# Rework of the start-up phase: uneven first weight pieces, start-up DMA queues and scheduling keys, warm-up transposes on TensorE, planner costs for GpSimd

A Trainium2 kernel in Tile, reviewed for correctness before it was run.

## The reference

~~~python
import math
import jax, jax.numpy as jnp
from jax import lax
import numpy as np
D_MODEL = 1024
BATCH = 1
SEQ = 256
DEPTH = 2
MEM_LEN = 256
D_FF = 2816
CONV_D = D_MODEL
CONV_K = 31
N_HEADS = 8
HEAD_DIM = 64
V_DIM = 2 * HEAD_DIM
QK_D = N_HEADS * 2 * HEAD_DIM
ATTN_D = N_HEADS * V_DIM
Q_BLOCK = 128
N_BUCKETS = 32
MAX_DISTANCE = 128
POOL_WINDOWS = (2, 4, 8, 16)
POOL_GROUPS = len(POOL_WINDOWS)
POOL_D = D_MODEL
POOL_GD = POOL_D // POOL_GROUPS
X_HEADS = 4
X_HEAD_DIM = D_MODEL // X_HEADS
X_D = X_HEADS * X_HEAD_DIM
N_BRANCH = 3
SPLITS = (2 * CONV_D,
          2 * CONV_D + QK_D,
          2 * CONV_D + 2 * QK_D,
          2 * CONV_D + 2 * QK_D + ATTN_D,
          2 * CONV_D + 2 * QK_D + ATTN_D + POOL_D)
IN_COLS = SPLITS[-1] + N_BRANCH * D_MODEL
RMS_EPS = 1e-6
LN_EPS = 1e-5
NEG_INF = -1e30
kernel_name = "hybrid_conv_diffattn_pool_macaron_trunk"
def rms_norm(x, g):
    xf = x.astype(jnp.float32)
    y = xf * lax.rsqrt(jnp.mean(xf * xf, axis=-1, keepdims=True) + RMS_EPS)
    return (y * g.astype(jnp.float32)).astype(x.dtype)
def layer_norm(x, g, b):
    xf = x.astype(jnp.float32)
    mu = jnp.mean(xf, axis=-1, keepdims=True)
    xc = xf - mu
    y = xc * lax.rsqrt(jnp.mean(xc * xc, axis=-1, keepdims=True) + LN_EPS)
    return (y * g.astype(jnp.float32) + b.astype(jnp.float32)).astype(x.dtype)
def swiglu(h, w1, w3, w2):
    return (jax.nn.silu(h @ w1) * (h @ w3)) @ w2
def t5_bucket(n):
    n = jnp.maximum(n, 0)
    max_exact = N_BUCKETS // 2
    nf = jnp.maximum(n, 1).astype(jnp.float32)
    large = max_exact + (jnp.log(nf / max_exact) / math.log(MAX_DISTANCE / max_exact)
                         * (N_BUCKETS - max_exact)).astype(jnp.int32)
    large = jnp.minimum(large, N_BUCKETS - 1)
    return jnp.where(n < max_exact, n, large)
def conv_branch(u, w_dw, b_dw, ln_g, ln_b, w_pw):
    a, gt = jnp.split(u, 2, axis=-1)
    z = a * jax.nn.sigmoid(gt)
    z = lax.conv_general_dilated(z, w_dw[:, None, :], window_strides=(1,),
                                 padding=((CONV_K - 1, 0),),
                                 dimension_numbers=('NWC', 'WIO', 'NWC'),
                                 feature_group_count=CONV_D) + b_dw
    z = jax.nn.silu(layer_norm(z, ln_g, ln_b))
    return z @ w_pw
def diff_attention(q, k, v, lam, lam_init, subln_g, rel_bias):
    B, S = q.shape[0], q.shape[1]
    lamf = lam.astype(jnp.float32)
    lam_full = (jnp.exp(jnp.sum(lamf[0] * lamf[1])) - jnp.exp(jnp.sum(lamf[2] * lamf[3])) + lam_init)
    scale = HEAD_DIM ** -0.5
    n_blocks = S // Q_BLOCK
    k_pos = jnp.arange(S)
    qb = q.reshape(B, n_blocks, Q_BLOCK, N_HEADS, 2, HEAD_DIM).transpose(1, 0, 2, 3, 4, 5)
    def block(args):
        i, qi = args
        q_pos = i * Q_BLOCK + jnp.arange(Q_BLOCK)
        rel = q_pos[:, None] - k_pos[None, :]
        bias = rel_bias.astype(jnp.float32)[t5_bucket(rel)]
        logits = jnp.einsum('bqhmd,bkhmd->bhmqk', qi, k).astype(jnp.float32) * scale
        logits = logits + bias.transpose(2, 0, 1)[None, :, None]
        logits = jnp.where((rel >= 0)[None, None, None], logits, NEG_INF)
        p = jax.nn.softmax(logits, axis=-1)
        p = p[:, :, 0] - lam_full * p[:, :, 1]
        return jnp.einsum('bhqk,bkhv->bqhv', p.astype(v.dtype), v)
    out = lax.map(block, (jnp.arange(n_blocks), qb))
    out = out.transpose(1, 0, 2, 3, 4).reshape(B, S, N_HEADS, V_DIM)
    out = rms_norm(out, subln_g) * (1.0 - lam_init)
    return out.reshape(B, S, ATTN_D)
def pool_branch(u, w_grp, scale, w_o):
    B, S = u.shape[0], u.shape[1]
    uf = u.astype(jnp.float32).reshape(B, S, POOL_GROUPS, POOL_GD)
    cz = jnp.pad(jnp.cumsum(uf, axis=1), ((0, 0), (1, 0), (0, 0), (0, 0)))
    t = jnp.arange(S)
    outs = []
    for g, w in enumerate(POOL_WINDOWS):
        c = cz[:, :, g]
        prev = jnp.pad(c, ((0, 0), (w - 1, 0), (0, 0)))[:, :S]
        cnt = jnp.minimum(t + 1, w).astype(jnp.float32)[None, :, None]
        outs.append((c[:, 1:] - prev) / cnt)
    pooled = (jnp.stack(outs, axis=2) - uf).astype(u.dtype)
    y = jnp.einsum('bsgc,gcd->bsgd', pooled, w_grp).reshape(B, S, POOL_D) * scale
    return y @ w_o
def cross_attention(h, mem_n, wq, wkv, wo):
    B, S = h.shape[0], h.shape[1]
    M = mem_n.shape[1]
    q = (h @ wq).reshape(B, S, X_HEADS, X_HEAD_DIM)
    k, v = jnp.split(mem_n @ wkv, 2, axis=-1)
    k = k.reshape(B, M, X_HEADS, X_HEAD_DIM)
    v = v.reshape(B, M, X_HEADS, X_HEAD_DIM)
    logits = jnp.einsum('bshd,bmhd->bhsm', q, k).astype(jnp.float32) * (X_HEAD_DIM ** -0.5)
    p = jax.nn.softmax(logits, axis=-1)
    o = jnp.einsum('bhsm,bmhd->bshd', p.astype(v.dtype), v).reshape(B, S, X_D)
    return o @ wo
def mixer_block(h, w_in, conv_dw, conv_dw_b, conv_ln_g, conv_ln_b, conv_pw,
                lam, lam_init, subln_g, attn_o, rel_bias, pool_w, pool_scale, pool_o, w_out):
    B, S = h.shape[0], h.shape[1]
    u = h @ w_in
    u_conv, q, k, v, u_pool, gates = jnp.split(u, SPLITS, axis=-1)
    y_conv = conv_branch(u_conv, conv_dw, conv_dw_b, conv_ln_g, conv_ln_b, conv_pw)
    q = q.reshape(B, S, N_HEADS, 2, HEAD_DIM)
    k = k.reshape(B, S, N_HEADS, 2, HEAD_DIM)
    v = v.reshape(B, S, N_HEADS, V_DIM)
    y_attn = diff_attention(q, k, v, lam, lam_init, subln_g, rel_bias) @ attn_o
    y_pool = pool_branch(u_pool, pool_w, pool_scale, pool_o)
    g = jax.nn.sigmoid(gates.reshape(B, S, N_BRANCH, D_MODEL))
    merged = g[:, :, 0] * y_conv + g[:, :, 1] * y_attn + g[:, :, 2] * y_pool
    return merged @ w_out
def setup_inputs(seed: int = 0) -> dict:
    key = jax.random.key(seed)
    ks = jax.random.split(key, 24)
    f32 = jnp.float32
    def nrm(k, shape, scale):
        return jax.random.normal(k, shape, f32) * scale
    L = DEPTH
    return {
        "x": nrm(ks[0], (BATCH, SEQ, D_MODEL), 1.0),
        "mem": nrm(ks[1], (BATCH, MEM_LEN, D_MODEL), 1.0),
        "norm_g": 1.0 + nrm(ks[2], (L, 8, D_MODEL), 0.05),
        "ffn_w1": nrm(ks[3], (L, 2, D_MODEL, D_FF), D_MODEL ** -0.5),
        "ffn_w3": nrm(ks[4], (L, 2, D_MODEL, D_FF), D_MODEL ** -0.5),
        "ffn_w2": nrm(ks[5], (L, 2, D_FF, D_MODEL), D_FF ** -0.5),
        "w_in": nrm(ks[6], (L, D_MODEL, IN_COLS), D_MODEL ** -0.5),
        "conv_dw": nrm(ks[7], (L, CONV_K, CONV_D), CONV_K ** -0.5),
        "conv_dw_b": nrm(ks[8], (L, CONV_D), 0.02),
        "conv_ln_g": 1.0 + nrm(ks[9], (L, CONV_D), 0.05),
        "conv_ln_b": nrm(ks[10], (L, CONV_D), 0.02),
        "conv_pw": nrm(ks[11], (L, CONV_D, D_MODEL), CONV_D ** -0.5),
        "attn_lam": nrm(ks[12], (L, 4, HEAD_DIM), 0.1),
        "attn_subln": 1.0 + nrm(ks[13], (L, V_DIM), 0.05),
        "attn_o": nrm(ks[14], (L, ATTN_D, D_MODEL), ATTN_D ** -0.5),
        "rel_bias": nrm(ks[15], (N_BUCKETS, N_HEADS), 0.5),
        "pool_w": nrm(ks[16], (L, POOL_GROUPS, POOL_GD, POOL_GD), POOL_GD ** -0.5),
        "pool_scale": 1.0 + nrm(ks[17], (L, POOL_D), 0.1),
        "pool_o": nrm(ks[18], (L, POOL_D, D_MODEL), POOL_D ** -0.5),
        "w_out": nrm(ks[19], (L, D_MODEL, D_MODEL), D_MODEL ** -0.5),
        "mem_norm": 1.0 + nrm(ks[20], (L, D_MODEL), 0.05),
        "xattn_q": nrm(ks[21], (L, D_MODEL, X_D), D_MODEL ** -0.5),
        "xattn_kv": nrm(ks[22], (L, D_MODEL, 2 * X_D), D_MODEL ** -0.5),
        "xattn_o": nrm(ks[23], (L, X_D, D_MODEL), X_D ** -0.5),
    }
def reference(x, mem, norm_g, ffn_w1, ffn_w3, ffn_w2, w_in, conv_dw, conv_dw_b, conv_ln_g, conv_ln_b,
              conv_pw, attn_lam, attn_subln, attn_o, rel_bias, pool_w, pool_scale, pool_o, w_out,
              mem_norm, xattn_q, xattn_kv, xattn_o):
    for l in range(DEPTH):
        ng = norm_g[l]
        lam_init = 0.8 - 0.6 * math.exp(-0.3 * l)
        h = rms_norm(x, ng[0])
        x = x + 0.5 * rms_norm(swiglu(h, ffn_w1[l, 0], ffn_w3[l, 0], ffn_w2[l, 0]), ng[1])
        h = rms_norm(x, ng[2])
        y = mixer_block(h, w_in[l], conv_dw[l], conv_dw_b[l], conv_ln_g[l], conv_ln_b[l], conv_pw[l],
                        attn_lam[l], lam_init, attn_subln[l], attn_o[l], rel_bias,
                        pool_w[l], pool_scale[l], pool_o[l], w_out[l])
        x = x + rms_norm(y, ng[3])
        h = rms_norm(x, ng[4])
        y = cross_attention(h, rms_norm(mem, mem_norm[l]), xattn_q[l], xattn_kv[l], xattn_o[l])
        x = x + rms_norm(y, ng[5])
        h = rms_norm(x, ng[6])
        x = x + 0.5 * rms_norm(swiglu(h, ffn_w1[l, 1], ffn_w3[l, 1], ffn_w2[l, 1]), ng[7])
    return x
_drawn_inputs = setup_inputs
def setup_inputs(seed=0):
    import zlib
    import numpy as np
    out = dict(_drawn_inputs(seed))
    spreads = {}
    factors = {'conv_dw_b': 2.911, 'conv_ln_b': 6.554, 'attn_lam': 3.0}
    for name, (base, spread) in spreads.items():
        noise = np.random.default_rng([zlib.crc32(name.encode()), seed]).standard_normal(out[name].shape)
        drawn = base * np.exp(spread * noise) if base else spread * noise
        out[name] = __import__('jax').numpy.asarray(drawn.astype(out[name].dtype))
    for name, factor in factors.items():
        out[name] = (out[name] * factor).astype(out[name].dtype)
    return out
~~~

## The kernel before

This version passed the check below.

Parts that the change does not touch are left out, as marked.

~~~python
import bisect
import math
from collections import deque
from contextlib import ExitStack
import concourse.bass as bass
import concourse.tile as tile
from concourse import mybir
from concourse._compat import with_exitstack
from concourse.masks import make_identity
F32 = mybir.dt.float32
F32R = mybir.dt.float32r
AF = mybir.ActivationFunctionType
ALU = mybir.AluOpType
AX = mybir.AxisListType
TABLE = {AF.Silu: 0, AF.Tanh: 1, AF.Exp: 1}
P = 128
D = 1024
T = 256
NB = D // P
NPAIR = NB // 2
DFF = 2816
LAYERS = 2
CONV_K = 31
HEADS = 8
XHEADS = 4
BUCKETS = 32
MAX_DIST = 128
WINDOWS = (2, 4, 8, 16)
EPS = 1e-6
LN_EPS = 1e-5
NEG = -1e30
CW = 256
WIDE = 512
PART_KB = 4
PE_KB = 0.65
CONV_SPAN = 200.0
TAP = lambda s: s % 2
PART_BUFS = 5
STAGE_BUFS = 5
AHEAD = 2
AHEAD_OF = 400
CROSS_LAT = 180.0
SAME_LAT = 125.0
DMA_LAT = 300.0
SLACK = 3.0
URGE = 15.0
PAIR_KEY = 2.5
WAIT_SHARE = 0.6
WAIT_DUE = 20.0
START_KEY = -13.0
HORIZON = 15.0
STRICT = ("wst", "whi", "wlo")
MM_BANKS = 4
AT_BANKS = 4
ACT_BUFS = 49
TMP_BUFS = 4
TAP_BUFS = 2
HELD_BUFS = 6
def bucket_ranges():
    import numpy as np
    n = np.arange(T, dtype=np.float32)
    half = BUCKETS // 2
    large = half + (np.log(np.maximum(n, 1) / np.float32(half)).astype(np.float32)
                    / np.float32(math.log(MAX_DIST / half))
                    * np.float32(BUCKETS - half)).astype(np.int32)
# ... lines 66 to 73 left out
def free_box(ap):
    dims = [tuple(d) for d in ap.ap]
    ps, pn = dims[0]
    span = 1 + sum(s * (n - 1) for s, n in dims[1:])
    if ps == 0:
        return 0, 1, ap.offset, ap.offset + span
# ... lines 80 to 90 left out
class Op:
    __slots__ = ("i", "q", "calls", "cost", "func", "dma", "deps", "succ", "key", "due", "tiles", "banks", "left",
                 "ready", "start", "end", "fixed")
    def __init__(self, i, q, key):
        self.i, self.q, self.key = i, q, key
        self.calls, self.cost, self.func, self.dma = [], 0.0, None, 0
        self.deps, self.succ, self.tiles, self.banks = {}, [], [], []
        self.ready, self.fixed = 0.0, False
class Queue:
    def __init__(self, plan, name, eng):
# ... lines 101 to 103 left out
class Plan:
    NAMES = ("PE", "DVE", "ACT", "POOL", "SP")
    def __init__(self, nc):
        self.nc = nc
        for name, attr in zip(self.NAMES, ("tensor", "vector", "scalar", "gpsimd", "sync")):
            setattr(self, attr, Queue(self, name, getattr(nc, attr)))
        self.ops, self.seen, self.tag, self.bufs = [], {}, {}, {}
        self.open = self.behind = None
        self.now, self.free_key = 0.0, False
    def tile(self, pool, tag, bufs, shape, dt):
        t = pool.tile(list(shape), dt, name=tag, tag=tag, bufs=bufs)
        self.tag[t.tensor.name] = tag
        self.bufs[tag] = bufs
        return t
    def begin(self):
        self.open = []
    def close(self, fixed=True):
        for op in self.open:
            op.fixed = fixed
        self.open = None
    def add(self, queue, fn, args, kw):
# ... lines 125 to 137 left out
        else:
            op = Op(len(self.ops), queue.name, math.inf if self.free_key else self.now)
            self.ops.append(op)
            if self.open is not None:
                self.open.append(op)
        if self.behind is not None:
            self.dep(op, self.behind, 0.0)
            self.behind = None
        op.calls.append((getattr(queue.eng, fn), args, kw))
        op.cost += self.price(op, queue.name, fn, outs, ins, args, kw)
        for r in ins:
            self.touch(op, r, False)
        for w in outs:
            self.touch(op, w, True)
        return op
    def touch(self, op, ap, write):
        name = ap.tensor.name
        space = str(ap.space)
        psum = bass.MemoryType.PSUM in space
        box = (0, 1, 0, 1) if bass.MemoryType.DRAM in space.upper() else free_box(ap)
        if psum and op.q == "PE":
            whole = (0, P, 0, 1 << 20)
        log = self.seen.setdefault(name, [])
        keep = []
        for o, b, w in log:
            if o is op:
                keep.append((o, b, w))
                continue
            same = o.q == op.q
            if psum and write and w and op.q == "PE" and same:
                self.dep(op, o, 0.0)
                keep.append((o, b, w))
                continue
            if (w or write) and meet(b, box):
                if o.dma:
                    lat = DMA_LAT
                elif same:
                    lat = 0.0 if (not w or op.q == "PE") else SAME_LAT
                else:
                    lat = CROSS_LAT
                self.dep(op, o, lat)
                if write and covers(box, b) and not (psum and op.q == "PE"):
                    continue
            keep.append((o, b, w))
        if not any(o is op and b == box and w == write for o, b, w in keep):
            keep.append((op, box, write))
        self.seen[name] = keep
        if name in self.tag and name not in op.tiles:
            op.tiles.append(name)
        if psum and name not in op.banks:
            op.banks.append(name)
    @staticmethod
    def dep(op, o, lat):
        op.deps[o.i] = max(op.deps.get(o.i, 0.0), lat)
    def price(self, op, q, fn, outs, ins, args, kw):
        out = outs[0]
        n = free_size(out)
        if fn == "dma_start":
            size = 4
            for d in out.ap:
                size *= d[1]
            op.dma = max(size, 1)
            return {"SP": 60.0, "ACT": 60.0, "POOL": 1000.0}[q]
        psum = any(bass.MemoryType.PSUM in str(a.space) for a in ins + outs)
        scal = sum(1 for a in ins if free_size(a) == 1 and n > 1)
        if q == "PE":
            if fn == "matmul" and kw["lhsT"].dtype == F32R:
                return (n + 32) / 2.4
            return max(n / (1.2 if fn == "transpose" else 0.6), 180.0 if n == 1 else 107.0) + 2.0
        if q == "DVE":
            if fn in ("tensor_scalar", "tensor_copy"):
                return 68.0 + (1.0417 if psum else 0.52) * n + 61.0 * scal
            if fn == "tensor_tensor_reduce":
                return 68.0 + 1.0417 * n
            if fn == "tensor_reduce":
                n = free_size(kw["in_"])
                return 68.0 + 1.0417 * n
            if fn == "scalar_tensor_tensor":
                return 68.0 + 1.0417 * n + 61.0 * scal
            return 68.0 + 1.0417 * n
        if q == "ACT":
            op.func = kw.get("func")
            return (51.0 if psum else 93.0) + 0.833 * n + 93.0 * min(scal, 1) + (93.0 if "accum_out" in kw else 0.0)
        if n <= 4:
            return 640.0
        return 150.0 + 2.1 * n
    def order(self):
        ops = self.ops
        for o in ops:
            for d in o.deps:
                ops[d].succ.append(o)
            o.left = len(o.deps)
            o.due = o.key
        for o in reversed(ops):
            if o.fixed:
                continue
            slack = SLACK if o.key == math.inf else 0.0
            for s in o.succ:
                o.due = min(o.due, s.due - (o.cost + o.dma / 360.0 + s.deps[o.i]) / 1e3 - slack)
        users, first = {}, {}
        for o in ops:
            for t in o.tiles:
                users[t] = users.get(t, 0) + 1
                first[t] = min(first.get(t, math.inf), o.due)
        waiting = {}
        for t, k in first.items():
            waiting.setdefault(self.tag[t], []).append((k, t))
        for w in waiting.values():
            w.sort()
        slots = {g: [0.0] * n for g, n in self.bufs.items()}
        got, last = set(), {}
        bank = {}
        free = {q: 0.0 for q in self.NAMES}
        avail = {q: [] for q in self.NAMES}
        hw = ring = head = 0.0
        table = None
        for o in ops:
            if not o.left:
                bisect.insort(avail[o.q], (o.due, o.i))
        done = []
        def earliest(o):
# ... lines 259 to 264 left out
            for x in o.tiles:
# ... lines 266 to 268 left out
                fr = slots[g]
                if not fr:
                    return None
                w = waiting[g]
                if w[0][1] != x and (g in STRICT or len(fr) < 2):
                    return None
                t = max(t, fr[0] if w[0][1] == x else fr[1])
            return t
        while len(done) < len(ops):
            best = None
            for q in self.NAMES:
                f = free[q]
                pick, soon = None, None
                for j, (_, i) in enumerate(avail[q]):
# ... lines 283 to 348 left out
    def emit(self, tc):
        done = self.order()
        E = mybir.EngineType
# ... lines 352 to 358 left out
class Trunk:
    def __init__(self, ctx, tc, ins, out):
        self.tc, self.real, self.a, self.out = tc, tc.nc, ins, out
        self.nc = Plan(tc.nc)
        pool = lambda name, bufs, **kw: ctx.enter_context(tc.tile_pool(name=name, bufs=bufs, **kw))
# ... lines 364 to 372 left out
        self.steps = []
        self.now = 0.0
        self.idle = []
    def t2k(self, dt=F32):
        return self.nc.tile(self.act, "t2k", ACT_BUFS, [P, 2, T], dt)
    def tmp(self, dt=F32):
        return self.nc.tile(self.tmpp, "tmp", TMP_BUFS, [P, 2, T], dt)
    def held(self, dt=F32):
        return self.nc.tile(self.heldp, "held", HELD_BUFS, [P, 2, T], dt)
    def mm_ps(self):
        return self.nc.tile(self.mmp, "mm", MM_BANKS, [P, 2, T], F32)
    def two_ps(self):
        return tuple(self.mm_ps()[:, 0, :] for _ in range(2))
    def at_ps(self, shape=(P, 2, T)):
        return self.nc.tile(self.atp, "at", AT_BANKS, shape, F32)
    def tiny(self, shape, bufs=20):
        return self.nc.tile(self.small, "tiny" + "x".join(map(str, shape[1:])), bufs, shape, F32)
    def spawn(self, gen, urgent=True):
        self.resume((gen, 0.0))
    def resume(self, job):
        gen, late = job
        outer = self.nc.now
        while True:
            self.nc.now = max(outer, self.now) + late
            try:
                wait = next(gen)
            except StopIteration:
                break
            if not callable(wait):
                late += wait
            elif not wait():
                self.idle.append((wait, (gen, 0.0)))
                break
        self.nc.now = outer
    def poll(self):
        again = True
        while again:
            again = False
            for i, (cond, job) in enumerate(self.idle):
                if cond():
                    del self.idle[i]
                    self.resume(job)
                    again = True
                    break
    def tick(self, dt):
        self.now += dt
        self.nc.now = self.now
        self.poll()
    def need(self, cond):
        self.poll()
        assert cond()
    def load_parts(self, spec, kbs):
        nc = self.nc
        nc.free_key = True
        srcs, nk = spec
        stages = []
        cols = sum(src.shape[2] for src in srcs)
        kbs = kbs * CW // cols
        view = lambda t, n: t.rearrange("p k c -> p (k c)").rearrange("p (k c) -> p k c", c=cols)[:, :n, :]
        for k0 in range(0, nk, kbs):
            n = min(kbs, nk - k0)
            st = view(nc.tile(self.wp, "wst", STAGE_BUFS, [P, PART_KB, CW], F32), n)
            c0 = 0
            for src in srcs:
                nc.sync.dma_start(out=st[:, :, c0:c0 + src.shape[2]], in_=src[:, k0:k0 + n, :])
                c0 += src.shape[2]
            stages.append(st)
        out = []
        for w in stages:
            n = w.shape[1]
            hi = view(nc.tile(self.wp, "whi", PART_BUFS, [P, PART_KB, CW], F32R), n)
            lo = view(nc.tile(self.wp, "wlo", PART_BUFS, [P, PART_KB, CW], F32R), n)
            nc.scalar.copy(hi, w)
            nc.vector.tensor_tensor(lo, w, hi.bitcast(F32), ALU.subtract)
            out += [(hi[:, i, :], lo[:, i, :]) for i in range(n)]
        nc.free_key = False
        return out
    @staticmethod
    def chunk(w, c0, k0=0, nk=NB, cols=CW):
        return ((w[k0 * P:(k0 + nk) * P, c0:c0 + cols].rearrange("(kb p) c -> p kb c", p=P),), nk)
    @staticmethod
    def beside(*chunks):
        return tuple(c[0][0] for c in chunks), chunks[0][1]
    def run(self):
        flat = [(i, c) for i, s in enumerate(self.steps) for c in s.chunks]
        loaded = {}
        ptr, used = 0, 0
        for i, s in enumerate(self.steps):
            used += len(s.chunks)
            while ptr < len(flat) and ptr < used + AHEAD:
                loaded.setdefault(flat[ptr][0], []).append(self.load_parts(flat[ptr][1], 2 if ptr < 2 else PART_KB))
                ptr += 1
            s.fn(loaded.pop(i, []))
    def step(self, chunks, fn):
        self.steps.append(Step(chunks, fn))
    def mm_fm(self, jobs, by_block=False, after_block=None, blocks=(0, 1)):
        nc = self.nc
        nk = max(len(j[1]) for j in jobs)
        if by_block:
            order = [(m, kb, j) for j in jobs for m in blocks for kb in range(nk)]
        else:
            order = [(m, kb, j) for kb in range(nk) for j in jobs for m in blocks]
        for m, kb, (ps, chunk, rhs, first, last) in order:
            n = len(chunk)
            if kb >= n:
                continue
            xh, xl = rhs[kb]
            wh, wl = (w[:, (m - blocks[0]) * P:(m - blocks[0] + 1) * P] for w in chunk[kb])
            self.tick(PE_KB / 2)
            nc.begin()
            for j, (l, r) in enumerate(((wh, xh), (wh, xl), (wl, xh))):
                pair = isinstance(ps, tuple)
                nc.tensor.matmul(ps[m] if pair else ps[:, m, :], lhsT=l, rhs=r,
                                 start=(first and kb == 0 and (pair or m == blocks[0]) and j == 0),
                                 stop=(last and kb == n - 1 and j == 2),
                                 skip_group_check=True)
            nc.close()
            if after_block and last and kb == n - 1:
                after_block(m)
    def mm_tm(self, ps, chunk, rows, first=True, last=True, late=0, after=None):
        nc = self.nc
        n = len(chunk)
        order = [(kb, t) for kb in range(n - late) for t in range(2)]
        order += [(kb, t) for t in range(2) for kb in range(n - late, n)]
        for kb, t in order:
            xh, xl = rows(kb, t)
            whi, wlo = chunk[kb]
            self.tick(PE_KB * whi.shape[-1] / WIDE)
            nc.begin()
            for j, (l, r) in enumerate(((xh, whi), (xl, whi), (xh, wlo))):
                nc.tensor.matmul(ps[t], lhsT=l, rhs=r, start=(first and kb == 0 and j == 0),
                                 stop=(last and kb == n - 1 and j == 2), skip_group_check=True)
            nc.close()
            if after and last and kb == n - 1:
                after(t)
    def tm_ps(self):
        return [self.mm_ps().rearrange("p a b -> p (a b)") for _ in range(2)]
    @staticmethod
    def rhs_of(xs, k0=0, n=NB):
        return [tuple(x[:, kb % 2, :] for x in xs[kb // 2]) for kb in range(k0, k0 + n)]
    @staticmethod
    def rows_of(xs):
# ... lines 515 to 519 left out
    def split_pair(self, src):
        return self.split(src, self.t2k(F32R), self.t2k(F32R))
    def split_scaled(self, src, cols, hi=None, lo=None, blocks=(0, 1)):
        nc = self.nc
        if hi is None:
            hi, lo = self.t2k(F32R), self.t2k(F32R)
        for m in blocks:
# ... lines 527 to 529 left out
        return hi, lo
    def col_sums(self, ps, src_blocks, ones, first, last):
        nc = self.nc
        n = len(src_blocks)
        for i, b in enumerate(src_blocks):
            for t in range(2):
                nc.tensor.matmul(ps[:, t:t + 1], lhsT=b[:, t * P:(t + 1) * P], rhs=ones,
                                 start=(first and i == 0 and t == 0), stop=(last and i == n - 1),
                                 skip_group_check=True)
    def inv_sqrt(self, src):
        r = self.tiny([P, 2])
        self.nc.gpsimd.tensor_tensor(r, src, self.mhalf[:, :2], ALU.pow)
        return r
    def spread(self, r, in_psum=False):
        nc = self.nc
        ps = self.at_ps((P, 2, P))
        for t in range(2):
            nc.tensor.transpose(out=ps[:, t, :], in_=r[:, t:t + 1].broadcast_to([P, P]), identity=self.ident)
        if in_psum:
            return ps.rearrange("p a b -> p (a b)")
        b = nc.tile(self.small, "spread", 3, [P, T], F32)
# ... lines 551 to 555 left out
    def sum_add(self, st, sq, direct=1):
        nc = self.nc
        st["n"] = st.get("n", 0) + 1
        if st["n"] > NPAIR - direct:
            st.setdefault("last", []).append(sq)
            return
        if st["n"] == 1:
# ... lines 563 to 576 left out
    def stat_close(self, st, ones):
        ps = self.at_ps((P, 2))
        blocks = [st["acc"][:, 0, :]] if "acc" in st else []
        for sq in st.get("last", []):
            blocks += [sq[:, m, :] for m in range(2)] if len(sq.shape) == 3 else [sq]
        self.col_sums(ps, blocks, ones, True, True)
        return ps
    def mean_square(self, st, eps):
        v = self.tiny([P, 2])
        self.nc.vector.tensor_scalar(v, self.stat_close(st, self.ones_mean), eps, None, op0=ALU.add)
        return v
    def tm_turn(self, rows):
        ps = self.at_ps((P, 4, P))
        for b in range(4):
            self.nc.tensor.transpose(out=ps[:, b, :], in_=rows[:, b * P:(b + 1) * P], identity=self.ident)
        return ps
    def quad(self, rows):
        ps = self.tm_turn(rows)
        to = [self.t2k(F32R).rearrange("p a (b c) -> p (a b) c", c=P) for _ in range(2)]
        return self.split(ps, *to)
    def pre_norm(self, N, t, g, whole):
        nc = self.nc
        ss, v, r = self.tiny([P, 2]), N["v"][:, t:t + 1], N["r"][:, t:t + 1]
        def stats():
            for h in range(2):
                sq = self.tmp().rearrange("p a b -> p (a b)")
                nc.scalar.activation(out=sq, in_=self.x[t][h], func=AF.Square, accum_out=ss[:, h:h + 1])
            nc.vector.tensor_tensor(v, ss[:, :1], ss[:, 1:], ALU.add)
            nc.vector.tensor_scalar(v, v, 1.0 / D, EPS, op0=ALU.mult, op1=ALU.add)
            nc.gpsimd.tensor_tensor(r, v, self.mhalf[:, :1], ALU.pow)
        if whole:
            stats()
        for h in range(2):
            rows = self.x[t][h]
            if whole:
                rows = self.held().rearrange("p a b -> p (a b)")
                nc.vector.tensor_scalar(rows, self.x[t][h], r, None, op0=ALU.mult)
            ps = self.tm_turn(rows)
            for b in range(4 * h, 4 * h + 4):
                if len(N["xs"]) <= b // 2:
                    N["xs"].append([self.t2k(F32R).rearrange("p t (m c) -> p t m c", c=P) for _ in range(2)])
                hi, lo = (x[:, t, b % 2, :] for x in N["xs"][b // 2])
                src = ps[:, b % 4, :]
                nc.scalar.activation(out=hi, in_=src, func=AF.Copy, scale=g[b])
                nc.vector.scalar_tensor_tensor(out=lo, in0=src, scalar=g[b], in1=hi.bitcast(F32),
                                               op0=ALU.mult, op1=ALU.subtract)
        if not whole:
            nc.now += URGE
            stats()
            nc.now -= URGE
        N["done"] = t + 1
    def inputs(self):
        return {"xs": [], "done": 0, "v": self.tiny([P, 2]), "r": self.tiny([P, 2])}
    @staticmethod
    def in_rows(N):
        return lambda kb, t: tuple(x[:, t, kb % 2, :] for x in N["xs"][kb // 2])
    @staticmethod
    def in_cols(N):
        return [tuple(x[:, :, kb % 2, :] for x in N["xs"][kb // 2]) for kb in range(NB)]
    def out_steps(self, w, rows, groups, n_post, share, eps, n_pre, whole):
        nc = self.nc
        N = None if n_pre is None else self.inputs()
        S = {"yg": {}, "gb": []}
        def begin():
            g = self.a["norm_g"][n_post[0], n_post[1]]
            for h in range(2):
                S["gb"].append(self.t2k().rearrange("p a b -> p (a b)"))
                nc.sync.dma_start(out=S["gb"][h], in_=g[h * WIDE:(h + 1) * WIDE].partition_broadcast(P))
            S["ss"] = self.tiny([P, 2, 2])
            S["v"] = self.tiny([P, 2])
# ... lines 647 to 662 left out
        def finish(t):
            yield -URGE
            v, r = self.tiny([P, 2]), self.tiny([P, 2])
            nc.vector.scalar_tensor_tensor(out=v[:, :1], in0=S["ss"][:, t, 1:], scalar=share,
                                           in1=S["v"][:, t:t + 1], op0=ALU.mult, op1=ALU.add)
            nc.gpsimd.tensor_tensor(r[:, :1], v[:, :1], self.mhalf[:, :1], ALU.pow)
            for h in range(2):
                to = self.x[t][h] if N else S["yg"][t, h]
                nc.vector.scalar_tensor_tensor(out=to, in0=S["yg"][t, h], scalar=r[:, :1], in1=self.x[t][h],
                                               op0=ALU.mult, op1=ALU.add)
                if not N:
                    for i in range(2):
                        c = slice(i * CW, (i + 1) * CW)
                        (nc.sync, nc.scalar)[i].dma_start(
                            out=self.out[0, t * P:(t + 1) * P, h * WIDE + i * CW:h * WIDE + (i + 1) * CW], in_=to[:, c])
            if N:
                self.pre_norm(N, t, self.gcols(*n_pre), whole)
        def products(h, k0, n, first, last, late):
            def fn(ch):
                if h == 0 and first:
                    begin()
                if first:
                    S["ps"] = self.tm_ps()
# ... lines 686 to 695 left out
        return N
    def gcols(self, l, n):
        return [self.ng[:, (l * 8 + n) * NB + b:(l * 8 + n) * NB + b + 1] for b in range(NB)]
    def ffn(self, l, i, N, n_pre, whole, at_down=()):
# ... lines 700 to 745 left out
        V = {}
# ... lines 747 to 783 left out
    def conv_ops(self, l, C, p):
# ... lines 785 to 789 left out
        for s in range(CONV_K):
            nc.now = max(self.now, start + CONV_SPAN * (p + s / CONV_K) / NPAIR)
            if TAP(s):
                pr = nc.tile(self.tmpp, "tap", TAP_BUFS, [P, 2, T], F32)
# ... lines 794 to 840 left out
    def mixer(self, l, N, n_pre, whole, fill_mid, split_mem):
# ... lines 842 to 845 left out
        C, Q = {"z": [], "acc": [None] * NPAIR, "sum": {}, "xs": []}, {"q": [], "k": [], "v": {}}
        PL, G = {"in": [], "xs": []}, {"t": {}, "m": {}, "xs": {}}
# ... lines 848 to 915 left out
        H = {}
        def head(h):
# ... lines 918 to 933 left out
            for mp in range(2):
                L = Ls[mp]
# ... lines 936 to 1035 left out
    def cross(self, l, N, M, fill, n_pre, whole):
        nc = self.nc
        a = self.a
        X = {"q": [], "xs": []}
# ... lines 1040 to 1047 left out
        def head(h, qps):
# ... lines 1049 to 1070 left out
            for t in range(2):
                nc.vector.tensor_scalar(e[:, t, :], e[:, t, :], rc[:, t:t + 1], None, op0=ALU.mult)
            yield 5.5
            pt = self.at_ps()
            for t in range(2):
                for b in range(2):
                    nc.tensor.transpose(out=pt[:, b, t * P:(t + 1) * P], in_=e[:, t, b * P:(b + 1) * P],
                                        identity=self.ident)
            ph, pl = self.split(pt, self.held(F32R), self.held(F32R))
            yield 1.8
            yield lambda: None not in M["v"].get(h // 2, [None])
            o = self.at_ps()
            vs = [[x[:, h % 2, :] for x in half] for half in M["v"][h // 2]]
            for d in range(2):
                c = slice(d * P, (d + 1) * P)
                nc.begin()
                for b in range(2):
                    vh, vl = vs[b]
                    for j, (x, y) in enumerate(((vh, ph), (vl, ph), (vh, pl))):
                        nc.tensor.matmul(o[:, d, :], lhsT=x[:, c], rhs=y[:, b, :],
                                         start=(d == 0 and b == 0 and j == 0), stop=(b == 1 and j == 2),
                                         skip_group_check=True)
                nc.close(False)
            X["xs"].append(self.split_pair(o))
        for hs in ((0, 1), (2,), (3,)):
            self.step([self.chunk(a["xattn_q"][l], h * CW) for h in hs], q_step(*hs))
        for f in fill:
            self.step(*f)
        def rows():
            self.need(lambda: len(X["xs"]) == NPAIR)
            return self.rows_of(X["xs"])
        return self.out_steps(a["xattn_o"][l], rows, ((8,), (8,)), (l, 5), 1.0 / D, EPS, n_pre, whole)
    def pcol(self, name, l, b):
        i = self.prow[name] + l * NB + b
        return self.pc[:, i:i + 1]
    def transposed(self, src, rows, dst):
        nc = self.nc
        ps = self.at_ps((P, P))
        nc.tensor.transpose(out=ps[:, :rows], in_=src[:rows, :], identity=self.ident[:rows, :rows])
        nc.vector.tensor_copy(dst, ps[:, :rows])
    def prologue(self):
        nc, a, c = self.nc, self.a, self.const
        q = nc.gpsimd
        self.ident = c.tile([P, P], F32, name="ident")
        make_identity(self.real, self.ident)
        def rows_in(eng, src):
            tiles = [[self.t2k().rearrange("p a b -> p (a b)") for _ in range(2)] for _ in range(2)]
            for h in range(2):
                for t in range(2):
                    eng.dma_start(out=tiles[t][h], in_=src[t * P:(t + 1) * P, h * 512:(h + 1) * 512])
            return tiles
        def rows_block(tiles, t, b):
            return tiles[t][b // 4][:, b % 4 * P:(b % 4 + 1) * P]
        ngr = self.held()[:, 0, :P]
        nc.now = -20.0
        nc.sync.dma_start(out=ngr, in_=a["norm_g"].rearrange("l n (b p) -> (l n b) p", p=P))
        nc.now = 0.0
        self.x = [[c.tile([P, WIDE], F32, name="x%d%d" % (t, h)) for h in range(2)] for t in range(2)]
        for t in range(2):
            for h in range(2):
                nc.sync.dma_start(out=self.x[t][h], in_=a["x"][0, t * P:(t + 1) * P, h * WIDE:(h + 1) * WIDE])
        self.mhalf = c.tile([P, 4], F32, name="mhalf")
        nc.gpsimd.memset(self.mhalf, -0.5)
        self.ones_mean = c.tile([P, 1], F32, name="ones_mean")
        nc.gpsimd.memset(self.ones_mean, 1.0 / D)
        self.ones_mean4 = c.tile([P, 1], F32, name="ones_mean4")
        nc.gpsimd.memset(self.ones_mean4, 4.0 / D)
        self.inv_cnt = c.tile([P, 16], F32, name="inv_cnt")
        for t in range(16):
            nc.gpsimd.memset(self.inv_cnt[:, t:t + 1], 1.0 / (t + 1))
        def to_fm(rows, p):
            ps = self.at_ps()
            for m in range(2):
                b = 2 * p + m
                for t in range(2):
                    nc.tensor.transpose(out=ps[:, m, t * P:(t + 1) * P], in_=rows_block(rows, t, b),
                                        identity=self.ident)
            return ps
        def row_var(rows):
            s4 = self.tiny([P, 2, 2])
            for t in range(2):
                for h in range(2):
                    sq = self.tmp().rearrange("p a b -> p (a b)")
                    nc.scalar.activation(out=sq, in_=rows[t][h], func=AF.Square, accum_out=s4[:, t, h:h + 1])
            ss, v = self.tiny([P, 2]), self.tiny([P, 2])
            nc.vector.tensor_tensor(ss, s4[:, :, 0], s4[:, :, 1], ALU.add)
            nc.vector.tensor_scalar(v, ss, 1.0 / D, EPS, op0=ALU.mult, op1=ALU.add)
            return v
        self.ng = c.tile([P, P], F32, name="ng")
        nc.now = -20.0
        self.transposed(ngr, P, self.ng)
        for t in range(2):
            nc.now = START_KEY + 2 * PAIR_KEY * t
            self.pre_norm(self.first, t, self.gcols(0, 0), False)
        nc.now = 0.0
        self.to_fm, self.row_var, self.rows_in = to_fm, row_var, rows_in
        self.spawn(self.setup(), False)
    def prologue_params(self):
        nc, a, c = self.nc, self.a, self.const
        q = nc.gpsimd
        names = ["conv_dw_b", "conv_ln_g", "conv_ln_b", "pool_scale", "mem_norm"]
        self.prow = {n: i * LAYERS * NB for i, n in enumerate(names)}
        rows = len(names) * LAYERS * NB + LAYERS
        pr = self.held()[:, 0, :P]
        for n in names:
            q.dma_start(out=pr[self.prow[n]:self.prow[n] + LAYERS * NB, :],
                        in_=a[n].rearrange("l (b p) -> (l b) p", p=P))
        q.dma_start(out=pr[rows - LAYERS:rows, :], in_=a["attn_subln"])
        lam_in = self.held()[0:1].rearrange("o a b -> o (a b)")
# ... lines 1180 to 1185 left out
        rb_in = c.tile([HEADS, BUCKETS], F32, name="rb_in")
        q.dma_start(out=rb_in, in_=a["rel_bias"].rearrange("b h -> h b"))
        yield 20.0
        self.pc = c.tile([P, P], F32, name="pc")
        self.transposed(pr, rows, self.pc[:, :rows])
        self.taps = c.tile([P, ndw], F32, name="taps")
# ... lines 1192 to 1194 left out
        self.subln = c.tile([P, LAYERS], F32, name="subln")
# ... lines 1196 to 1200 left out
    def prologue_attention(self):
# ... lines 1202 to 1209 left out
        ls = c.tile([1, LAYERS * 2], F32, name="lam_sum")
        nc.vector.tensor_reduce(out=ls, in_=prod, axis=AX.X, op=ALU.add)
        le = c.tile([1, LAYERS * 2], F32, name="lam_exp")
        nc.scalar.activation(out=le, in_=ls, func=AF.Exp)
        nl = c.tile([1, LAYERS], F32, name="lam_neg")
# ... lines 1215 to 1219 left out
        nc.gpsimd.memset(one_row, 1.0)
        yield 12.0
        ps = self.at_ps((P, LAYERS))
        nc.tensor.matmul(ps, lhsT=one_row, rhs=nl, start=True, stop=True)
        self.nlam = c.tile([P, LAYERS], F32, name="nlam")
        nc.vector.tensor_copy(self.nlam, ps)
        W = 2 * T
# ... lines 1227 to 1231 left out
        bd = self.dram.tile([HEADS, W], F32, name="bias_dram")
        q.dma_start(out=bd, in_=bv)
        self.bias = c.tile([P, HEADS, T], F32, name="bias")
# ... lines 1235 to 1239 left out
        for p in range(HEADS // 2):
            q.dma_start(out=hks[p], in_=bass.AP(bd.tensor, bd.offset + 2 * p * W, [[1, P], [W, 2], [1, T]]))
        yield 20.0
        turn = self.held(F32R)[:, 0, :P]
        nc.scalar.copy(turn, flip)
        for p in range(HEADS // 2):
            ps = self.at_ps()
            for i, x in enumerate(self.split_pair(hks[p])):
                nc.tensor.matmul(ps.rearrange("p a b -> p (a b)"), lhsT=turn, rhs=x.rearrange("p a b -> p (a b)"),
                                 start=i == 0, stop=i == 1)
            nc.vector.tensor_copy(self.bias[:, 2 * p:2 * p + 2, :], ps)
    def prologue_memory(self):
        nc, a = self.nc, self.a
        q = nc.gpsimd
        self.mem_dram = self.dram.tile([NPAIR, P, 2, T], F32, name="mem_dram")
        mrows = self.rows_in(q, a["mem"][0])
        r = self.inv_sqrt(self.row_var(mrows))
        for t in range(2):
            for h in range(2):
                nc.vector.tensor_scalar(mrows[t][h], mrows[t][h], r[:, t:t + 1], None, op0=ALU.mult)
        yield 20.0
        for p in range(NPAIR):
            m = self.held()
            yield 2.0
            nc.vector.tensor_copy(m, self.to_fm(mrows, p))
            q.dma_start(out=self.mem_dram[p], in_=m)
    def build(self):
        self.layers()
        self.prologue()
        self.run()
        self.nc.emit(self.tc)
    def layers(self):
        M = [{"k": {}, "v": {}} for _ in range(LAYERS)]
        k = lambda l, *ps: [self.mem_k(l, M[l], p) for p in ps]
        v = lambda l, *hs: [self.mem_v(l, M[l], h) for h in hs]
        split = lambda l: ([], self.mem_split(l, M[l]))
        def setup():
            yield 8.0
            self.spawn(self.prologue_params(), False)
            yield 25.0
            self.spawn(self.prologue_attention(), False)
            yield 10.0
            self.spawn(self.prologue_memory(), False)
        self.setup = setup
        at_norm = {0: k(0, 0, 1), 1: k(1, 2, 3)}
        before_q = {0: k(0, 2, 3), 1: v(1, 0)}
        after_q = {0: v(0, 0, 1) + [split(1)], 1: v(1, 1)}
        N = self.first = self.inputs()
        for l in range(LAYERS):
            N = self.ffn(l, 0, N, (l, 2), True, at_down=[split(0)[1]] if l == 0 else [])
            for f in at_norm[l]:
                self.step(*f)
            N = self.mixer(l, N, (l, 4), True, [], split(l))
            for f in before_q[l]:
                self.step(*f)
            N = self.cross(l, N, M[l], after_q[l], (l, 6), False)
            if l + 1 < LAYERS:
                for f in k(1, 0):
                    self.step(*f)
                N = self.ffn(l, 1, N, (l + 1, 0), False)
                for f in k(1, 1):
                    self.step(*f)
            else:
                self.ffn(l, 1, N, None, False)
@with_exitstack
def trunk_kernel(ctx: ExitStack, tc: tile.TileContext, ins, out):
    Trunk(ctx, tc, ins, out).build()
_INS = ["x", "mem", "norm_g", "ffn_w1", "ffn_w3", "ffn_w2", "w_in", "conv_dw", "conv_dw_b", "conv_ln_g", "conv_ln_b",
        "conv_pw", "attn_lam", "attn_subln", "attn_o", "rel_bias", "pool_w", "pool_scale", "pool_o", "w_out",
        "mem_norm", "xattn_q", "xattn_kv", "xattn_o"]
def kernel(**inputs):
    import numpy as np
    import concourse.bacc as bacc
    from concourse.bass_utils import run_bass_kernel_spmd
    nc = bacc.Bacc("TRN2", target_bir_lowering=False, num_devices=1)
    arrays, ins = {}, {}
    for name in _INS:
        v = np.ascontiguousarray(inputs[name])
        arrays["in_%s_dram" % name] = v
        ins[name] = nc.dram_tensor("in_%s_dram" % name, v.shape, mybir.dt.from_np(v.dtype), kind="ExternalInput").ap()
    out = nc.dram_tensor("out_0_dram", (1, T, D), F32, kind="ExternalOutput").ap()
# ... lines 1321 to 1325 left out
~~~

## The change

The change shortens the time before the first FFN matmul. The first weight chunk is loaded in pieces of 1, 1, 2, 2 and 2 k-blocks with early keys. The `x` and `norm_g` loads are shared between the SP and ACT queues, and a run of identity transposes keeps TensorE busy from the beginning. The first norm takes its priority from the matmuls that use it, GpSimd costs in the planner are lowered, and the memory prologue moves 15 units later.

~~~diff
--- before.py
+++ after.py
@@ -35,8 +35,10 @@
 PE_KB = 0.65
 CONV_SPAN = 200.0
 TAP = lambda s: s % 2
 PART_BUFS = 5
+FIRST_PARTS = (1, 1, 2, 2, 2)
+WARM = 14
 STAGE_BUFS = 5
 AHEAD = 2
 AHEAD_OF = 400
 CROSS_LAT = 180.0
@@ -46,9 +48,8 @@
 URGE = 15.0
 PAIR_KEY = 2.5
 WAIT_SHARE = 0.6
 WAIT_DUE = 20.0
-START_KEY = -13.0
 HORIZON = 15.0
 STRICT = ("wst", "whi", "wlo")
 MM_BANKS = 4
 AT_BANKS = 4
@@ -196,9 +197,9 @@
             size = 4
             for d in out.ap:
                 size *= d[1]
             op.dma = max(size, 1)
-            return {"SP": 60.0, "ACT": 60.0, "POOL": 1000.0}[q]
+            return {"SP": 60.0, "ACT": 60.0, "POOL": 550.0}[q]
         psum = any(bass.MemoryType.PSUM in str(a.space) for a in ins + outs)
         scal = sum(1 for a in ins if free_size(a) == 1 and n > 1)
         if q == "PE":
             if fn == "matmul" and kw["lhsT"].dtype == F32R:
@@ -217,8 +218,10 @@
             return 68.0 + 1.0417 * n
         if q == "ACT":
             op.func = kw.get("func")
             return (51.0 if psum else 93.0) + 0.833 * n + 93.0 * min(scal, 1) + (93.0 if "accum_out" in kw else 0.0)
+        if fn == "memset":
+            return 40.0 + n
         if n <= 4:
             return 640.0
         return 150.0 + 2.1 * n
     def order(self):
@@ -420,33 +423,36 @@
         self.poll()
     def need(self, cond):
         self.poll()
         assert cond()
-    def load_parts(self, spec, kbs):
+    def load_parts(self, spec, sizes=None):
         nc = self.nc
         nc.free_key = True
         srcs, nk = spec
         stages = []
         cols = sum(src.shape[2] for src in srcs)
-        kbs = kbs * CW // cols
+        full = PART_KB * CW // cols
+        sizes = sizes or [min(full, nk - k0) for k0 in range(0, nk, full)]
         view = lambda t, n: t.rearrange("p k c -> p (k c)").rearrange("p (k c) -> p k c", c=cols)[:, :n, :]
-        for k0 in range(0, nk, kbs):
-            n = min(kbs, nk - k0)
+        for k0, n in zip((sum(sizes[:i]) for i in range(len(sizes))), sizes):
+            nc.free_key = sizes is not FIRST_PARTS
+            nc.now = self.now if nc.free_key else -19.5 + k0
             st = view(nc.tile(self.wp, "wst", STAGE_BUFS, [P, PART_KB, CW], F32), n)
             c0 = 0
             for src in srcs:
                 nc.sync.dma_start(out=st[:, :, c0:c0 + src.shape[2]], in_=src[:, k0:k0 + n, :])
                 c0 += src.shape[2]
             stages.append(st)
         out = []
-        for w in stages:
+        for k0, w in zip((sum(sizes[:i]) for i in range(len(sizes))), stages):
+            nc.now = self.now if nc.free_key else -8.0 + 0.7 * k0
             n = w.shape[1]
             hi = view(nc.tile(self.wp, "whi", PART_BUFS, [P, PART_KB, CW], F32R), n)
             lo = view(nc.tile(self.wp, "wlo", PART_BUFS, [P, PART_KB, CW], F32R), n)
             nc.scalar.copy(hi, w)
             nc.vector.tensor_tensor(lo, w, hi.bitcast(F32), ALU.subtract)
             out += [(hi[:, i, :], lo[:, i, :]) for i in range(n)]
-        nc.free_key = False
+        nc.now, nc.free_key = self.now, False
         return out
     @staticmethod
     def chunk(w, c0, k0=0, nk=NB, cols=CW):
         return ((w[k0 * P:(k0 + nk) * P, c0:c0 + cols].rearrange("(kb p) c -> p kb c", p=P),), nk)
@@ -459,9 +465,9 @@
         ptr, used = 0, 0
         for i, s in enumerate(self.steps):
             used += len(s.chunks)
             while ptr < len(flat) and ptr < used + AHEAD:
-                loaded.setdefault(flat[ptr][0], []).append(self.load_parts(flat[ptr][1], 2 if ptr < 2 else PART_KB))
+                loaded.setdefault(flat[ptr][0], []).append(self.load_parts(flat[ptr][1], None if ptr else FIRST_PARTS))
                 ptr += 1
             s.fn(loaded.pop(i, []))
     def step(self, chunks, fn):
         self.steps.append(Step(chunks, fn))
@@ -593,9 +599,9 @@
     def quad(self, rows):
         ps = self.tm_turn(rows)
         to = [self.t2k(F32R).rearrange("p a (b c) -> p (a b) c", c=P) for _ in range(2)]
         return self.split(ps, *to)
-    def pre_norm(self, N, t, g, whole):
+    def pre_norm(self, N, t, g, whole, free=False):
         nc = self.nc
         ss, v, r = self.tiny([P, 2]), N["v"][:, t:t + 1], N["r"][:, t:t + 1]
         def stats():
             for h in range(2):
@@ -605,8 +611,9 @@
             nc.vector.tensor_scalar(v, v, 1.0 / D, EPS, op0=ALU.mult, op1=ALU.add)
             nc.gpsimd.tensor_tensor(r, v, self.mhalf[:, :1], ALU.pow)
         if whole:
             stats()
+        nc.free_key = free
         for h in range(2):
             rows = self.x[t][h]
             if whole:
                 rows = self.held().rearrange("p a b -> p (a b)")
@@ -619,8 +626,9 @@
                 src = ps[:, b % 4, :]
                 nc.scalar.activation(out=hi, in_=src, func=AF.Copy, scale=g[b])
                 nc.vector.scalar_tensor_tensor(out=lo, in0=src, scalar=g[b], in1=hi.bitcast(F32),
                                                op0=ALU.mult, op1=ALU.subtract)
+        nc.free_key = False
         if not whole:
             nc.now += URGE
             stats()
             nc.now -= URGE
@@ -1122,14 +1130,22 @@
         def rows_block(tiles, t, b):
             return tiles[t][b // 4][:, b % 4 * P:(b % 4 + 1) * P]
         ngr = self.held()[:, 0, :P]
         nc.now = -20.0
-        nc.sync.dma_start(out=ngr, in_=a["norm_g"].rearrange("l n (b p) -> (l n b) p", p=P))
-        nc.now = 0.0
+        nc.scalar.dma_start(out=ngr, in_=a["norm_g"].rearrange("l n (b p) -> (l n b) p", p=P))
         self.x = [[c.tile([P, WIDE], F32, name="x%d%d" % (t, h)) for h in range(2)] for t in range(2)]
         for t in range(2):
             for h in range(2):
-                nc.sync.dma_start(out=self.x[t][h], in_=a["x"][0, t * P:(t + 1) * P, h * WIDE:(h + 1) * WIDE])
+                nc.now = -20.0 + h
+                (nc.sync, nc.scalar)[t].dma_start(out=self.x[t][h],
+                                                  in_=a["x"][0, t * P:(t + 1) * P, h * WIDE:(h + 1) * WIDE])
+        warm = self.at_ps()
+        nc.now = -21.0
+        nc.begin()
+        for _ in range(WARM):
+            nc.tensor.transpose(out=warm[:, 0, :P], in_=self.ident, identity=self.ident)
+        nc.close()
+        nc.now = 0.0
         self.mhalf = c.tile([P, 4], F32, name="mhalf")
         nc.gpsimd.memset(self.mhalf, -0.5)
         self.ones_mean = c.tile([P, 1], F32, name="ones_mean")
         nc.gpsimd.memset(self.ones_mean, 1.0 / D)
@@ -1159,10 +1175,10 @@
         self.ng = c.tile([P, P], F32, name="ng")
         nc.now = -20.0
         self.transposed(ngr, P, self.ng)
         for t in range(2):
-            nc.now = START_KEY + 2 * PAIR_KEY * t
-            self.pre_norm(self.first, t, self.gcols(0, 0), False)
+            nc.now = 2.0 + 2 * PAIR_KEY * t
+            self.pre_norm(self.first, t, self.gcols(0, 0), False, True)
         nc.now = 0.0
         self.to_fm, self.row_var, self.rows_in = to_fm, row_var, rows_in
         self.spawn(self.setup(), False)
     def prologue_params(self):
@@ -1277,9 +1293,9 @@
             yield 8.0
             self.spawn(self.prologue_params(), False)
             yield 25.0
             self.spawn(self.prologue_attention(), False)
-            yield 10.0
+            yield 25.0
             self.spawn(self.prologue_memory(), False)
         self.setup = setup
         at_norm = {0: k(0, 0, 1), 1: k(1, 2, 3)}
         before_q = {0: k(0, 2, 3), 1: v(1, 0)}
~~~

## The check

The check is the build for the chip, then a run in the instruction-level simulator with its race detector on. The run must end, and the outputs must be finite and agree with the reference within bounds. The ways it can end:

A. it passes
B. a data race: two accesses to the same memory (SBUF, PSUM or DRAM) that nothing orders, a PSUM bank conflict among them
C. a semaphore race: a wait that different increments can meet, or an increment or clear that is not ordered with a wait and can change what the wait sees
D. deadlock or hang: instructions wait on each other for ever, whether the build finds the cycle, the simulator stops, or the run times out
E. NaN or inf turns up in an output or on the way
F. wrong values: finite, but they differ from the reference by more than the check allows
G. a read of memory that was never written or still holds another tile's data, or an access out of bounds
H. the build refuses the kernel: no space, an operand or instruction that the hardware rules do not allow, or a check of the builder such as low-precision accumulation
I. the chip stops the program with an error

## The review, before the run

All instructions but those of `make_identity` still pass through `Plan`, which reorders them under recorded dependencies and simulated slots, and then through Tile, which supplies the semaphores. The change can therefore break shapes, recording order or slot order. It cannot drop a wait by hand.

**Slots of the strict tags (least trusted).** `FIRST_PARTS = (1, 1, 2, 2, 2)` makes five pieces, and `STAGE_BUFS` and `PART_BUFS` are both 5. Chunk 0 can fill `wst`, `whi` and `wlo` alone, and strict tags allocate in order of due.
- For `wst`, chunk 0 has DMA keys -19.5, -18.5, -17.5, -15.5 and -13.5. If the first step interleaves two chunks, chunk 1's first DMA is due near 0.98 less costs and three slacks, about -12.3. It comes sixth and needs only the stage freed by piece 0.
- For `whi`, chunk 0 is due at about -8.5, -7.8, -7.3, -5.9 and -4.5, and chunk 1's first piece at about -7.5. That piece may come third and push chunk 0's last piece to sixth. In the order `for kb in range(nk) for j in jobs for m in blocks`, piece 0 is finished after the two kb 0 groups, so a slot returns.
- For `wlo`, chunk 0 is due from -8 to -3.8 and chunk 1 at about -3.3. The head is always reachable.
- With `by_block`, all five pieces stay held through m=0. Chunk 1's first matmul key is then about 5.5, so its `whi` is due near -2.9, after -4.5. Chunk 0 gets its five slots first.

No cycle appears in either mode. Emission follows an order in which a slot's last user precedes its next first write.

**Piece shapes.** The sizes sum to 8 = `NB`, the default `nk` of `chunk`. The largest piece is 2 k-blocks. That fits `PART_KB * CW` = 1024 elements at 256 columns and exactly at 512. Other chunks use `full`, which is what `PART_KB` gave before to all of them but chunk 1, which was cut with 2. `sizes is not FIRST_PARTS` compares the same module tuple, so the identity test holds. `out` still holds one pair per k-block, so the arithmetic and accumulation order are unchanged.

**Warm-up tile.** `warm = self.at_ps()` takes one of four `at` banks. Its 14 transposes read only `self.ident`, which `make_identity(self.real, self.ident)` emits first, so Tile sees the RAW dependency. Only TensorE writes the bank, in program order, and its next writer is TensorE too. The result is never read, but the `sq` scratch in `stats()` is already written and never read. The output is fp32 [128, 128] inside one 2 KiB bank, and the tile frees when its users are done.

**Free keys in `pre_norm`.** Ops with an infinite key take their due from successors. Every `hi`, `lo` and transpose feeds a matmul with a finite key. `nc.free_key = False` is restored before `stats()`, so the statistics keep keys 17 and 22, lowered if a consumer is earlier. The two row halves can tie on due, but `at` is not strict and neither half depends on the other.

**Memory prologue at +25.** A numeric yield only does `late += wait` in `resume`; the generator keeps recording. The write to `mem_dram` is therefore still recorded before any step runs `mem_split`, and its due follows that reader. No read of unwritten DRAM arises. `t2k` pressure is about 40 of 49 at that time: 8 norm tiles, some 16 hidden tiles, 4 memory rows and the bias tiles.

**DMA queues.** `nc.scalar.dma_start` already exists in `finish`, and `price` has an ACT entry. The `x` and `norm_g` loads are first writes with no waits. Their readers are tracked by tile.

**Planner costs.** The 550 ns DMA and the `memset` price change order only. Shared tiles and DRAM still go through `touch`.

**Names.** The visible use of `START_KEY` is gone, and the one visible caller of `load_parts` is updated. A use in the omitted lines would stop the build, which is unlikely.

Chances: A 0.87, B 0.02, C 0.01, D 0.04, E 0.01, F 0.01, G 0.01, H 0.03, I 0.00.

Forecast: A.

## The result

The version passed the check. It also gave the right result on a Trainium2 chip.

## Which parts matter

Each of these was run through the same check:

- the change without its part at lines 609 to 1127 (from `for h in range(2):`) of the kernel before: passed the check

## Why

The part of the change that could most directly alter numbers is `load_parts`. The pieces `FIRST_PARTS = (1, 1, 2, 2, 2)` sum to 8, and `chunk` loads `nk=NB` = 8 k-blocks by default. `k0` is the running sum of the sizes, so each `src[:, k0:k0 + n, :]` meets the next without gap or overlap. `out` still gets one `(hi, lo)` pair per k-block, and `mm_tm` consumes them in the same order. Sizes summing to 6 would have left out the last two k-blocks of the chunk. Not run.

A piece must also fit its slot of `PART_KB * CW` = 1024 elements. Two k-blocks take 512 elements at 256 columns and 1024 at 512.

The slots hold by count. There are five pieces, and `STAGE_BUFS` and `PART_BUFS` are both 5, so the first chunk can hold all its slots without waiting for its own early pieces. The tags are in `STRICT`, so the planner grants slots in order of due. The explicit keys (`-19.5 + k0` for the loads, `-8.0 + 0.7 * k0` for the split) mostly put the first chunk ahead of the second. Where the second comes between, a finished k-block returns a slot in the interleaved order.

A sixth piece would be the dangerous slip if the first step uses `by_block`. In code order, the holder's last reader of piece 0 is the m=1 matmul, after the whole of m=0. Within one PSUM tile, `touch` keeps those PE writes in order. The m=0 matmul on piece 6 would wait for a slot that piece 0 keeps until m=1. Whether the first step is `by_block` is in lines left out. Not run.

Nothing reads the value that the warm-up writes. `warm = self.at_ps()` is an ordinary tile of the `at` tag. Its 14 transposes read `self.ident`, which `make_identity(self.real, self.ident)` emits earlier, and Tile orders that pair. The output `warm[:, 0, :P]` is 128 fp32 columns of a one-bank tile, and only TensorE writes it. The `at` tag already passed between transposes and matmuls, and in the visible code the first matmul into each such tile has `start`.

The keys move order, not dependencies. `Plan.add` turns `free_key` into an infinite key, and `order` lowers `due` from the successors. The first norm's `hi` and `lo` tiles all feed matmuls with finite keys. The run without lines 609 to 1127 bears on this point. It drops the two `nc.free_key` assignments in `pre_norm` and keeps the `norm_g` load on SP, and it also passed. Correctness therefore does not rest on that part, and adding it broke nothing.

Moving the memory prologue later changes only keys. In `resume` a numeric yield does `late += wait` and the generator goes on recording. The `mem_dram` writes are recorded before the steps run, and `touch` treats a DRAM tensor as one box, so later readers depend on them.

The loads of `x` and `norm_g` on two queues first-write distinct tiles. Their readers depend on those tiles through `touch`, so the issuing queue does not matter.

The passing run shows that no reached line uses the removed `START_KEY`. It does not show how close the planner came to running out of `t2k`, `at` or weight slots. No run isolates the first pieces, the warm-up, the costs or the later memory prologue.

## On a chip

This version gave the right result on a Trainium2 chip, so the remaining question is speed: a simulator pass does not show that the warm-up helps. The TensorE page of the Trainium skill says the clock gate needs about 3.4 µs of sustained activity and that transpose mode does not count as busy in the same way. By the planner's own price, 14 transposes last about 1.5 µs; no timing is shown.

## The review in hindsight

The forecast was right. The deciding step was counting the strict slots: "Chunk 0 can fill `wst`, `whi` and `wlo` alone, and strict tags allocate in order of due." It then worked out dues for both orders of `mm_fm` instead of assuming one, since the first step's order is not visible. The check that "The sizes sum to 8 = `NB`" closed one route to a fault in the first chunk.

The treatment of free keys also held. The run without that part passed, which agrees with the view that those keys change only order.

One weakness is real. The figure "`t2k` pressure is about 40 of 49" depends partly on code in lines left out, so it is an estimate and closes nothing by itself. The passing run, not that figure, is what shows that the planner found an order. The review also did not say what a sixth first piece would do under `by_block`, though its own count leads straight there.

## What to carry to other kernels

When a load is cut into uneven pieces, check that the sizes sum to the blocks the consumer expects, that the largest piece fits its slot, and that the number of pieces held at once does not exceed the buffers of the tag. When a change only moves priorities in a planner that records dependencies, check that recording order and dependencies are untouched and that strict slot order stays feasible. Here the version with and the version without the free keys in `pre_norm` both passed.
